# A change to a kernel

A Trainium2 kernel in Tile for eight cores. Each change is traced through the code before it is run; then its result is given, and at the end why.

## The inputs

From the reference program:

~~~python
D_MODEL = 1024
BATCH = 1
SEQ = 512
DEPTH = 1
GRID_W = 64
CTX_LEN = 256
NORM_EPS = 1e-6
ROPE_BASE = 10000.0
MASK_VALUE = -1e30
DA_HEADS = 4
DA_HEAD_DIM = 64
Q_BLOCK = 128
WA_HEADS = 8
WA_KV_HEADS = 2
WA_GROUP = WA_HEADS // WA_KV_HEADS
WA_HEAD_DIM = 64
WINDOW = 128
BAND_BLOCK = WINDOW
QA_COLS = DA_HEADS * 2 * DA_HEAD_DIM
KA_COLS = DA_HEADS * 2 * DA_HEAD_DIM
VA_COLS = DA_HEADS * 2 * DA_HEAD_DIM
QB_COLS = WA_HEADS * WA_HEAD_DIM
KB_COLS = WA_KV_HEADS * WA_HEAD_DIM
VB_COLS = WA_KV_HEADS * WA_HEAD_DIM
IN_COLS = QA_COLS + KA_COLS + VA_COLS + QB_COLS + KB_COLS + VB_COLS
SPLIT_POINTS = [QA_COLS, QA_COLS + KA_COLS, QA_COLS + KA_COLS + VA_COLS,
                QA_COLS + KA_COLS + VA_COLS + QB_COLS,
                QA_COLS + KA_COLS + VA_COLS + QB_COLS + KB_COLS]
DA_OUT = DA_HEADS * 2 * DA_HEAD_DIM
WA_OUT = WA_HEADS * WA_HEAD_DIM
MIX_WIDTH = DA_OUT + WA_OUT
N_EXPERTS = 32
TOP_K = 4
D_EXPERT = 1024
SWIGLU_LIMIT = 7.0
def setup_float32(seed: int = 0) -> dict:
    key = jax.random.key(0)
    ks = jax.random.split(key, 24)
    D, L, E, F = D_MODEL, DEPTH, N_EXPERTS, D_EXPERT
    nrm = lambda k, s: jax.random.normal(k, s, jnp.float32)
    return {
        "x": nrm(ks[0], (BATCH, SEQ, D)),
        "c": nrm(ks[1], (BATCH, D)),
        "ctx": nrm(ks[2], (BATCH, CTX_LEN, D)),
        "c_ctx": nrm(ks[3], (D,)),
        "w_mod": nrm(ks[4], (L, D, 6 * D)) * (0.5 * D ** -0.5),
        "b_mod": nrm(ks[5], (L, 6 * D)) * 0.02,
        "norm1_g": 1.0 + 0.05 * nrm(ks[6], (L, D)),
        "w_in": nrm(ks[7], (L, D, IN_COLS)) * D ** -0.5,
        "lam_q1": 0.1 * nrm(ks[8], (L, DA_HEAD_DIM)),
        "lam_k1": 0.1 * nrm(ks[9], (L, DA_HEAD_DIM)),
        "lam_q2": 0.1 * nrm(ks[10], (L, DA_HEAD_DIM)),
        "lam_k2": 0.1 * nrm(ks[11], (L, DA_HEAD_DIM)),
        "subln_g": 1.0 + 0.05 * nrm(ks[12], (L, 2 * DA_HEAD_DIM)),
        "sink": 0.5 * nrm(ks[13], (L, WA_HEADS)),
        "w_out": nrm(ks[14], (L, MIX_WIDTH, D)) * MIX_WIDTH ** -0.5,
        "norm2_g": 1.0 + 0.05 * nrm(ks[15], (L, D)),
        "w_router": nrm(ks[16], (L, D, E)) * D ** -0.5,
        "b_router": 0.01 * nrm(ks[17], (L, E)),
        "w_gate_up": nrm(ks[18], (L, E, D, 2 * F)) * D ** -0.5,
        "b_gate_up": 0.01 * nrm(ks[19], (L, E, 2 * F)),
        "w_down": nrm(ks[20], (L, E, F, D)) * F ** -0.5,
        "b_down": 0.01 * nrm(ks[21], (L, E, D)),
        "final_g": 1.0 + 0.05 * nrm(ks[22], (D,)),
    }
def setup_float32(seed=0):
    import zlib
    import numpy as np
    out = dict(_drawn_inputs(seed))
    spreads = {}
    factors = {'norm1_g': 4.751,
     'lam_q1': 3.79,
     'lam_k1': 26.336,
     'lam_q2': 64.0,
     'subln_g': 4.238,
     'sink': 8.0,
     'b_router': 19.688,
     'b_gate_up': 42.533,
     'b_down': 52.503,
     'lam_k2': 3.713,
     'norm2_g': 2.863}
    for name, (base, spread) in spreads.items():
        noise = np.random.default_rng([zlib.crc32(name.encode()), seed]).standard_normal(out[name].shape)
        drawn = base * np.exp(spread * noise) if base else spread * noise
        out[name] = __import__('jax').numpy.asarray(drawn.astype(out[name].dtype))
    for name, factor in factors.items():
        out[name] = (out[name] * factor).astype(out[name].dtype)
    return out
def setup_inputs():
    return {k: jnp.asarray(v).astype(jnp.bfloat16) for k, v in setup_float32(0).items()}
~~~

## The kernel

This version passes the check below. Parts that the changes do not touch are left out, as marked.

~~~python
import numpy as np
from concourse import mybir
import concourse.bass as bass
BF = mybir.dt.bfloat16
F16 = mybir.dt.float16
F32 = mybir.dt.float32
I32 = mybir.dt.int32
AX = ("core_a", "core_b", "hbm")
ALU = mybir.AluOpType
ACT = mybir.ActivationFunctionType
XAX = mybir.AxisListType.X
G8 = [list(range(8))]
PSUM = bass.MemoryType.PSUM
C = 128
EPS = 1e-6
def input_shard_spec():
    return {
        "w_gate_up": (None, AX, None, None),
        "w_down": (None, AX, None, None),
        "b_gate_up": (None, AX, None),
        "sink": (None, AX),
    }
def _rope_tables():
    nf = 16
    inv = (10000.0 ** (-np.arange(nf, dtype=np.float64) / nf)).astype(np.float32)
# ... lines 26 to 36 left out
def _rot_T():
    R = np.zeros((128, 128), np.float32)
    for m in range(128):
        if m % 32 < 16:
            R[m, m + 16] = -1.0
        else:
            R[m, m - 16] = 1.0
    return R.T.copy()
def kernel(tc, ins, outs):
# ... lines 46 to 58 left out
    V, S, P, T = nc.vector, nc.scalar, nc.gpsimd, nc.tensor
    dma = nc.sync.dma_start
    adma = nc.scalar.dma_start
    with tc.tile_pool(name="const", bufs=1) as cp, tc.tile_pool(name="wts", bufs=2) as wp:
        rowsA = cp.tile([16, 128], BF, name="rowsA")
        rowsM = cp.tile([2, 128], BF, name="rowsM")
        rowsB = cp.tile([30, 128], BF, name="rowsB")
        v8 = lambda t: t.rearrange("a (k p) -> (a k) p", p=128)
        ident_b = cp.tile([128, 128], BF, name="ident_b")
        epsc = cp.tile([128, 1], F32, name="epsc")
        V.memset(epsc[:], EPS)
        dummy = cp.tile([128, 2], F32, name="dummy")
# ... lines 71 to 74 left out
        onef = cp.tile([128, 128], F32, name="onef")
        V.memset(onef[:], 1.0)
        nhalf = cp.tile([128, 8], F32, name="nhalf")
        V.memset(nhalf[:], -0.5)
        ones_h = cp.tile([128, 128], F16, name="ones_h")
        V.memset(ones_h[:], 1.0)
        ones_b = cp.tile([1, 128], BF, name="ones_b")
        V.memset(ones_b[:], 1.0)
        mean_b = cp.tile([128, 2], BF, name="mean_b")
        V.memset(mean_b[:, 0:1], 1.0 / 128)
        V.memset(mean_b[:, 1:2], 1.0 / 1024)
        iota_h = cp.tile([128, 128], F16, name="iota_h")
        P.iota(iota_h[:], [[1, 128]], base=0, channel_multiplier=0, allow_small_or_imprecise_dtypes=True)
        ident_h = cp.tile([128, 128], F16, name="ident_h")
        ident_f = cp.tile([128, 128], F32, name="ident_f")
        cols = cp.tile([128, 48], F32, name="cols")
        sil = cp.tile([128, 16], F16, name="sil")
        mod1 = cp.tile([128, 16, 2], F32, name="mod1")
        mod2 = cp.tile([128, 32], F32, name="mod2")
        lamsink = cp.tile([128, 6], F32, name="lamsink")
        x2T = cp.tile([128, 8, 64], F32, name="x2T")
        ysend = cp.tile([128, 8, 64], F16, name="ysend")
        ysendb = cp.tile([64, 8, 64], F16, name="ysendb")
        yra = cp.tile([128, 8, 64], F16, name="yra")
        yrb = cp.tile([64, 8, 64], F16, name="yrb")
        xTo = cp.tile([128, 8, 64], BF, name="xTo")
        small = cp.tile([1, 4, 64], BF, name="small")
        snk = cp.tile([1, 1], BF, name="snk")
        rt = cp.tile([128, 1280], F16, name="rt")
# ... lines 104 to 107 left out
        cb = cp.tile([128, 256], BF, name="cb")
        ml_b = cb[:, 0:128]
        mr_b = cb[:, 128:256]
        woa = cp.tile([128, 4, 1024], BF, name="woa")
        wob = cp.tile([64, 8, 1024], BF, name="wob")
        wr = cp.tile([128, 8, 32], BF, name="wr")
        brb = cp.tile([1, 32], BF, name="brb")
        bdn = cp.tile([32, 1024], BF, name="bdn")
        bgr = cp.tile([32, 256], BF, name="bgr")
        gb = cp.tile([128, 2, 32], F32, name="gb")
        a2 = cp.tile([128, 8], F32, name="a2")
        wrf = cp.tile([128, 8, 32], F32, name="wrf")
        sln = cp.tile([128, 1], F32, name="sln")
        x1 = cp.tile([128, 8, 64], F32, name="x1")
        crow = cp.tile([64, 32], F32, name="crow")
        wr32 = cp.tile([128, 8, 32], F32, name="wr32")
        brf = cp.tile([1, 32], F32, name="brf")
        sh2 = mod2[:, 8:16]
        ring = {}
        def chunk(gate=None):
            i = len(ring)
            if i >= 48:
                return
            e, c = divmod(i, 12)
            t = wp.tile([128, 2048], BF, name="w", bufs=24)
            ring[i] = t
            if gate is not None:
                P.tensor_copy(t[0:1, 0:1], gate)
            if c < 8:
# ... lines 137 to 141 left out
        with tc.tile_pool(name="ph1", bufs=1) as p1:
            hxT = p1.tile([128, 8, 768], F16, name="hxT")
            wq = p1.tile([128, 8, 128], BF, name="wq")
            wk = p1.tile([128, 8, 128], BF, name="wk")
            wv = p1.tile([128, 8, 192], BF, name="wv")
            wm2 = p1.tile([128, 8, 512], BF, name="wm2")
            xo = p1.tile([64, 1024], BF, name="xo")
            p0c = tc.tile_pool(name="ph0", bufs=1)
            p0 = p0c.__enter__()
            wm1 = p0.tile([128, 8, 256], BF, name="wm1")
            x_sb = p0.tile([128, 6, 1024], BF, name="x_sb")
# ... lines 153 to 159 left out
            with tc.tile_pool(name="ps1", bufs=1, space=PSUM, reuse_waits="tile") as pp:
                V.tensor_copy(ident_h[:], ident_b[:])
                V.tensor_copy(ident_f[:], ident_b[:])
                pr = pp.tile([128, 16], BF, name="pr", tag="s", bufs=2)
                T.transpose(pr[:], rowsA[:, :], ident_b[0:16, 0:16])
                V.tensor_copy(cols[:, 0:16], pr[:])
                et = p0.tile([128, 16], F32, name="et")
# ... lines 167 to 171 left out
                pm = pp.tile([128, 2, 2], F32, name="pm", tag="s", bufs=2)
# ... lines 173 to 175 left out
                prm = pp.tile([128, 2], BF, name="prm", tag="t", bufs=5)
                T.transpose(prm[:], rowsM[:, :], ident_b[0:2, 0:2])
                V.tensor_copy(cols[:, 16:18], prm[:])
                ms1 = p0.tile([128, 2, 2], F32, name="ms1")
# ... lines 180 to 185 left out
                ss = p0.tile([128, 6], F32, name="ss")
                xn = p0.tile([128, 6, 1024], F16, name="xn")
                def sumsq(n, eng):
                    if eng is S:
                        S.activation(xn[:, n, :], x_sb[:, n, :], ACT.Square, accum_out=ss[:, n:n + 1])
                    else:
                        V.scalar_tensor_tensor(xn[:, n, :], x_sb[:, n, :], 1.0, x_sb[:, n, :], ALU.mult, ALU.mult,
                                               accum_out=ss[:, n:n + 1])
                def rstd(n):
                    V.tensor_scalar(ss[:, n:n + 2], ss[:, n:n + 2], 1.0 / 1024, EPS, ALU.mult, ALU.add)
                    P.tensor_tensor(ss[:, n:n + 2], ss[:, n:n + 2], nhalf[:, 0:2], ALU.pow)
                def scale(n, eng):
                    for m, e in zip((n, n + 1), eng):
                        if e is S:
                            S.activation(xn[:, m, :], x_sb[:, m, :], ACT.Copy, scale=ss[:, m:m + 1])
                        else:
                            V.tensor_scalar(xn[:, m, :], x_sb[:, m, :], ss[:, m:m + 1], None, ALU.mult)
                warm = pp.tile([128, 512], F32, name="warm", tag="w", bufs=1)
                def warmup(src, n):
                    for _ in range(n):
                        T.matmul(warm[:], ident_b[:], src, start=True, stop=True)
# ... lines 207 to 243 left out
                prb = pp.tile([128, 30], BF, name="prb", tag="s", bufs=2)
# ... lines 245 to 247 left out
                amod = p0.tile([128, 8, 2], F32, name="amod")
# ... lines 249 to 253 left out
                for k in range(8):
                    pt = pp.tile([128, 4, 128], F16, name="pt", tag="t", bufs=5)
# ... lines 256 to 262 left out
                for k in range(8):
                    pt = pp.tile([128, 2, 128], F16, name="ptc", tag="t", bufs=5)
# ... lines 265 to 272 left out
            pAc = tc.tile_pool(name="phA", bufs=1, reuse_waits="tile")
            pA = pAc.__enter__()
            q16 = pA.tile([128, 512], F16, name="q16")
            k16 = pA.tile([128, 512], F16, name="k16")
            qrA = pA.tile([128, 512], F16, name="qrA")
            qrB = pA.tile([128, 512], F16, name="qrB")
            P.memset(qrA[64:128, :], 0.0)
            P.memset(qrB[0:64, :], 0.0)
            v16 = pA.tile([128, 6, 192], F16, name="v16")
            kr = pA.tile([128, 768], F16, name="kr")
            nm = pA.tile([128, 8], F32, name="nm")
            sm = pA.tile([128, 8], F32, name="sm")
            with tc.tile_pool(name="ps2", bufs=1, space=PSUM, reuse_waits="tile") as pp:
                def rope(dst, src, tag):
                    rp = pp.tile([128, 512], F32, name="rp", tag=tag, bufs=1)
                    T.matmul(rp[:], rotT_h, src, start=True, stop=True)
                    t1 = pA.tile([128, 512], F32, name="t1", bufs=2)
                    t2 = pA.tile([128, 512], F32, name="t2", bufs=2)
                    P.tensor_tensor(t1[:], src, cos_h, ALU.mult)
                    V.tensor_tensor(t2[:], rp[:], sin_h, ALU.mult)
                    for d_, rs in dst:
                        V.tensor_tensor(d_[rs, :], t1[rs, :], t2[rs, :], ALU.add)
                def vproj(n):
                    pv = pp.tile([128, 512], F32, name="pv", tag="tp", bufs=2)[:, 0:384]
                    for u in range(2):
                        for k in range(8):
                            T.matmul(pv[:, u * 192:(u + 1) * 192], hxT[:, k, (n + u) * 128:(n + u + 1) * 128], wv[:, k, :],
                                     start=k == 0, stop=k == 7)
                    S.copy(v16[:, n:n + 2, :], pv.rearrange("p (u f) -> p u f", u=2))
                ps = pp.tile([128, 512], F32, name="psk", tag="tp", bufs=2)
# ... lines 303 to 305 left out
                ps = pp.tile([128, 512], F32, name="psq", tag="tp", bufs=2)
# ... lines 307 to 311 left out
                ps = pp.tile([128, 512], F32, name="psc", tag="tp", bufs=2)
# ... lines 313 to 320 left out
                ops_ = pp.tile([128, 512], F32, name="o", tag="o", bufs=1)
                def scores(i):
                    n = i % 4
                    st = pp.tile([128, 1024], F32, name="st", tag="s2", bufs=2)
# ... lines 325 to 340 left out
                def soft(i, st):
                    sc, nk, tiles = st
                    V.tensor_reduce(nm[:, i:i + 1], sc, XAX, ALU.max, negate=True)
                    Pm = pA.tile([128, 768], F16, name="Pm", bufs=3)
                    S.activation(Pm[:, 0:nk], sc, ACT.Exp, bias=nm[:, i:i + 1], accum_out=sm[:, i:i + 1])
                    return Pm, tiles
                def turn(i, st):
                    Pm, tiles = st
                    V.reciprocal(sm[:, i:i + 1], sm[:, i:i + 1])
                    dg = pA.tile([128, 128], F16, name="dg", bufs=3)
                    V.tensor_scalar(dg[:], ident_h[:], sm[:, i:i + 1], None, ALU.mult)
                    nt = len(tiles)
                    pT = pA.tile([128, 6, 128], F16, name="pT", bufs=3)
                    for g0 in range(0, nt, 4):
                        ge = min(nt, g0 + 4)
                        tp = pp.tile([128, 4, 128], F32, name="tp", tag="tp", bufs=2)
# ... lines 357 to 362 left out
                    return pT, tiles
                def values(i, st):
                    pT, tiles = st
                    n = i % 4
                    ops, dst, vsl = (ops_[0:64, :], ysendb, slice(128, 192)) if i < 4 else (ops_, ysend, slice(0, 128))
                    for t, kt in enumerate(tiles):
                        T.matmul(ops[:, n * 128:(n + 1) * 128], v16[:, kt, vsl], pT[:, t, :], start=t == 0, stop=t == len(tiles) - 1)
                    V.tensor_copy(dst[:, 2 * n:2 * n + 2, :].rearrange("p s t -> p (s t)"), ops[:, n * 128:(n + 1) * 128])
                def modulation2(j):
                    if j == 0:
                        prb = pp.tile([128, 30], BF, name="prb2", tag="m", bufs=1)
                        T.transpose(prb[:], rowsB[:, :], ident_b[0:30, 0:30])
                        V.tensor_copy(cols[:, 26:48], prb[:, 8:30])
                        md["p"] = pp.tile([128, 4], F32, name="pm2", tag="m", bufs=1)
                        md["s"] = pA.tile([128, 4], F32, name="ms2")
# ... lines 378 to 380 left out
                    if j < 3:
                        return
                    V.tensor_tensor(ms2[:], pm2[:], cols[:, 42:46], ALU.add)
                    with tc.collective(replica_groups=G8, shared_outs=[mod2[:]], sems=1) as cc:
                        inc = cc.remote_dma_broadcast_einops(
# ... lines 386 to 388 left out
                def extras():
                    po = pp.tile([128, 8, 64], BF, name="po", tag="m", bufs=1)
# ... lines 391 to 393 left out
                    lt = pA.tile([1, 2, 64], F32, name="lt")
                    sv = small[:].rearrange("o (a b) d -> o a b d", b=2)
                    V.tensor_tensor(lt[:], sv[:, :, 0, :], sv[:, :, 1, :], ALU.mult)
                    l2 = pA.tile([1, 2], F32, name="l2")
                    V.tensor_reduce(l2[:], lt[:], XAX, ALU.add)
                    S.activation(l2[:], l2[:], ACT.Exp)
                    ls = pA.tile([1, 6], F32, name="ls")
                    P.memset(ls[:], 0.0)
                    nl = pA.tile([1, 2], F32, name="nl")
                    V.tensor_tensor(nl[:, 0:1], l2[:, 1:2], l2[:, 0:1], ALU.subtract)
                    V.tensor_scalar(nl[:, 0:1], nl[:, 0:1], -0.2, None, ALU.add)
                    V.tensor_scalar(nl[:, 1:2], nl[:, 0:1], -1.0, None, ALU.mult)
                    V.tensor_tensor(nl[:, 1:2], nl[:, 1:2], nl[:, 0:1], ALU.max)
# ... lines 407 to 411 left out
                    pl = pp.tile([128, 6], F32, name="pl", tag="m", bufs=1)
                    T.matmul(pl[:], onef[0:1, :], ls[:], start=True, stop=True)
                    V.tensor_copy(lamsink[:], pl[:])
                    V.tensor_scalar(sln[:], cols[:, 46:47], 0.8, None, ALU.mult)
                    P.tensor_copy(wr32[:], wr[:])
                    P.tensor_copy(brf[:], brb[:])
                    pb = pp.tile([128, 2, 32], BF, name="pbias", tag="m", bufs=1)
                    T.transpose(pb[:, 0, :], bgr[:, 0:256:2], ident_b[0:32, 0:32])
                    T.transpose(pb[:, 1, :], bgr[:, 1:256:2], ident_b[0:32, 0:32])
                    V.tensor_copy(gb[:, 0, :], pb[:, 0, :])
                    V.tensor_scalar(gb[:, 1, :], pb[:, 1, :], 1.0, None, ALU.add)
                sts, exs, tts = {}, {}, {}
                sts[0] = scores(0)
                sts[1] = scores(1)
                vproj(4)
                for i in range(10):
# ... lines 428 to 441 left out
                    if i == 5:
# ... lines 443 to 445 left out
                        for _ in range(2):
                            chunk(yrb[0:1, 0, 0:1])
                with tc.collective(replica_groups=G8, shared_outs=[yra[:]], sems=1) as cc:
                    inc2 = cc.remote_dma_broadcast_einops(yra[:], ysend[:], remote_sem=cc.sems[0], rearrange="R p S f -> S p R f")
                    cc.wait_inc(cc.sems[0], inc2, acquire=[yra[:]])
                px = pp.tile([128, 8, 64], F32, name="px", tag="m", bufs=1)
                for k in range(8):
                    for h in range(8):
                        T.matmul(px[:, k, :], wob[:, h, k * 128:(k + 1) * 128], yrb[:, h, :], start=h == 0, stop=h == 7)
                for k in range(8):
                    S.activation(x1[:, k, :], px[:, k, :], ACT.Copy, scale=mod2[:, k:k + 1])
            pAc.__exit__(None, None, None)
        p3c = tc.tile_pool(name="ph3", bufs=1)
        p3 = p3c.__enter__()
        hx2all = p3.tile([128, 4, 1024], F16, name="hx2all")
        gall = p3.tile([128, 4, 4], F32, name="gall")
        frecv = p3.tile([128, 8, 4, 128], F16, name="frecv")
        gT = p3.tile([32, 64], F16, name="gT")
        fgd = p3.tile([128, 8, 128], BF, name="fgd")
        fgr = p3.tile([8, 128], BF, name="fgr")
        fgc = p3.tile([128, 8], F32, name="fgc")
        for _ in range(6):
            chunk(yra[0:1, 0, 0:1])
        with tc.tile_pool(name="ph2", bufs=1) as p2, tc.tile_pool(name="ps4", bufs=1, space=PSUM, reuse_waits="tile") as pp:
            pd = pp.tile([128, 2], F32, name="pd", tag="a", bufs=2)
            px2 = [pp.tile([128, 4, 64], F32, name="px2a", tag="b", bufs=1)]
            pcr = pp.tile([64, 32], F32, name="pcr", tag="l", bufs=1)
            px2.append(pp.tile([128, 4, 64], F32, name="px2b", tag="b2", bufs=1))
            warm = pp.tile([128, 512], F32, name="warm3", tag="w", bufs=1)
            shw = p2.tile([128, 8, 64], F32, name="shw")
            S.copy(shw[0:1, 0, 0:1], yra[0:1, 0, 0:1])
            S.copy(shw[:], sh2.unsqueeze(2).to_broadcast([128, 8, 64]))
            yv = yra[:].rearrange("p (h c) t -> p h c t", c=2)
            d1 = p2.tile([128, 4, 64], F32, name="d1")
            V.tensor_scalar(d1[:], yv[:, :, 1, :], lamsink[:, 1:2], None, ALU.mult)
            d = p2.tile([128, 4, 64], F32, name="d")
            V.scalar_tensor_tensor(d[:], yv[:, :, 0, :], lamsink[:, 0:1], d1[:], ALU.mult, ALU.add)
            dsq = p2.tile([128, 4, 64], BF, name="dsq")
            V.tensor_tensor(dsq[:], d[:], d[:], ALU.mult)
            for c in range(2):
                T.matmul(pd[:, c:c + 1], dsq[:, 2 * c:2 * c + 2, :].rearrange("p h t -> p (h t)"), mean_b[:, 0:1], start=True, stop=True)
            for k in range(8):
                T.matmul(pcr[:], shw[:, k, :], wr32[:, k, :], start=k == 0, stop=False)
            T.matmul(pcr[:], onef[0:1, 0:64], brf[:], start=False, stop=True)
            S.copy(crow[:], pcr[:])
            for _ in range(3):
                T.matmul(warm[:, 0:256], ident_b[:], dsq[:].rearrange("p h t -> p (h t)"), start=True, stop=True)
            rd = p2.tile([128, 2], F32, name="rd")
            V.tensor_scalar(rd[:], pd[:], lamsink[:, 4:5], 1e-36, ALU.add, ALU.max)
            P.tensor_tensor(rd[:], rd[:], nhalf[:, 0:2], ALU.pow)
            dgr = p2.tile([128, 2, 128], F32, name="dgr")
            V.tensor_scalar(dgr[:, 0, :], ident_f[:], rd[:, 0:1], None, ALU.mult)
            S.activation(dgr[:, 1, :], ident_f[:], ACT.Copy, scale=rd[:, 1:2])
            prd = pp.tile([128, 256], F32, name="prd", tag="a", bufs=2)
            T.matmul(prd[:], onef[:], dgr[:].rearrange("p c j -> p (c j)"), start=True, stop=True)
            ya = p2.tile([128, 4, 64], F16, name="ya")
            V.scalar_tensor_tensor(ya[:].rearrange("p h t -> p (h t)"), d[:].rearrange("p h t -> p (h t)"), sln[:], prd[:],
                                   ALU.mult, ALU.mult)
            x1b = p2.tile([128, 8, 64], F32, name="x1b")
            V.tensor_copy(x1b[0:1, 0, 0:1], ya[0:1, 0, 0:1])
            V.tensor_tensor(x1b[:], x1[:], xTo[:], ALU.add)
            V.tensor_scalar(a2[:], mod2[:, 16:24], 1.0, None, ALU.add)
            V.tensor_tensor(a2[:], a2[:], cols[:, 26:34], ALU.mult)
            V.tensor_tensor(wrf[:], wr32[:], a2[:].unsqueeze(2).to_broadcast([128, 8, 32]), ALU.mult)
            xsq = p2.tile([128, 8, 64], BF, name="xsq")
            for k in range(8):
                for h in range(4):
                    T.matmul(px2[k // 4][:, k % 4, :], woa[:, h, k * 128:(k + 1) * 128], ya[:, h, :], start=h == 0, stop=h == 3)
            pvr = pp.tile([64, 1], F32, name="pvr", tag="a", bufs=2)
            plg = pp.tile([64, 32], F32, name="plog", tag="l", bufs=1)
            ptrs = []
            for hh in range(2):
                ks = slice(hh * 4, hh * 4 + 4)
                V.tensor_tensor(x2T[:, ks, :], px2[hh][:], mod2[:, hh * 4:hh * 4 + 4].unsqueeze(2).to_broadcast([128, 4, 64]), ALU.mult)
                V.tensor_tensor(x2T[:, ks, :], x2T[:, ks, :], x1b[:, ks, :], ALU.add)
                S.activation(xsq[:, ks, :], x2T[:, ks, :], ACT.Square)
            for hh in range(2):
                for k in range(hh * 4, hh * 4 + 4):
                    T.matmul(pvr[:], xsq[:, k, :], mean_b[:, 1:2], start=k == 0, stop=k == 7)
                ptr = pp.tile([64, 512], F32, name="ptr", tag="c", bufs=2)
# ... lines 526 to 528 left out
            for k in range(8):
                T.matmul(plg[:], x2T[:, k, :], wrf[:, k, :], start=k == 0, stop=k == 7)
            r2 = p2.tile([64, 1], F32, name="r2")
            V.tensor_scalar(r2[:], pvr[:], EPS, None, ALU.add)
            P.tensor_tensor(r2[:], r2[:], nhalf[0:64, 0:1], ALU.pow)
            hx2t = p2.tile([64, 1024], F16, name="hx2t")
            S.activation(hx2t[:, 0:512], ptrs[0][:], ACT.Copy, scale=r2[:])
            S.activation(hx2t[:, 512:1024], ptrs[1][:], ACT.Copy, scale=r2[:])
            lg = p2.tile([64, 32], F32, name="lg")
            V.scalar_tensor_tensor(lg[:], plg[:], r2[:], crow[:], ALU.mult, ALU.add)
            m8 = p2.tile([64, 8], F32, name="m8")
            V.max(m8[:], lg[:])
            sel = p2.tile([64, 32], F32, name="sel")
            V.tensor_scalar(sel[:], lg[:], m8[:, 3:4], None, ALU.is_ge)
            nmx = p2.tile([64, 1], F32, name="nmx")
            V.tensor_scalar(nmx[:], m8[:, 0:1], -1.0, None, ALU.mult)
            ex = p2.tile([64, 32], F32, name="ex")
            S.activation(ex[:], lg[:], ACT.Exp, bias=nmx[:])
            S.activation(dummy[0:64, 1:2], ex[:, 0:1], ACT.Sigmoid)
            gs = p2.tile([64, 1], F32, name="gs")
            ex2 = p2.tile([64, 32], F32, name="ex2")
            V.scalar_tensor_tensor(ex2[:], ex[:], 1.0, sel[:], ALU.mult, ALU.mult, accum_out=gs[:])
            V.reciprocal(gs[:], gs[:])
            gsend = p2.tile([64, 32], F32, name="gsend")
# ... lines 553 to 563 left out
            pgt = pp.tile([32, 64], F32, name="pgt", tag="a", bufs=2)
            T.transpose(pgt[:], gsend[:], ident_f[0:64, 0:64])
            V.tensor_copy(gT[:], pgt[:])
            wrm = p2.tile([128, 512], BF, name="wrm")
            V.memset(wrm[:], 0.0)
            for src, n in ((sel, 4), (gsend, 2)):
                V.tensor_copy(wrm[0:1, 0:1], src[0:1, 0:1])
                for _ in range(n):
                    T.matmul(warm[:], ident_b[:], wrm[:], start=True, stop=True)
        P.tensor_copy(fgr[0:1, 0:1], gall[0:1, 0, 0:1])
        dma(out=fgr[:], in_=ins["final_g"][:].rearrange("(k p) -> k p", p=128))
        while len(ring) < 24:
            chunk(gall[0:1, 0, 0:1])
        sel4 = p3.tile([128, 4, 4], F16, name="sel4")
        V.tensor_scalar(sel4[:], gall[:], 0.0, None, ALU.is_gt)
        g16 = p3.tile([128, 4, 4], F16, name="g16")
        V.tensor_copy(g16[:], gall[:])
        pos = p3.tile([128, 4, 4], F32, name="pos")
        cnt = p3.tile([128, 4], F32, name="cnt")
        off = p3.tile([128, 4, 4], F32, name="off")
        with tc.tile_pool(name="ps5", bufs=1, space=PSUM) as pp:
            pc = pp.tile([128, 16], F32, name="pc")
            T.matmul(pc[:], tri_h, sel4[:].rearrange("p q e -> p (q e)"), start=True, stop=False)
            for q in range(3):
                T.matmul(pc[:, 4 * q + 4:16].rearrange("p (q e) -> p q e", e=4), ones_h[:],
                         sel4[:, q:q + 1, :].to_broadcast([128, 3 - q, 4]), start=False, stop=q == 2)
            V.tensor_scalar(off[:], sel4[:], -4096.0, 4096.0, ALU.mult, ALU.add)
            V.tensor_tensor(pos[:].rearrange("p q e -> p (q e)"), pc[:], off[:].rearrange("p q e -> p (q e)"), ALU.add)
        pMc = tc.tile_pool(name="phM", bufs=1, reuse_waits="tile")
        pM = pMc.__enter__()
        fsend = [pM.tile([128, 8, 128], F16, name=f"fsend{i}") for i in range(4)]
        def prep(pp, e):
            Sm = pM.tile([128, 4, C], F16, name="Sm", bufs=2)
            for q in range(4):
                V.tensor_scalar(Sm[:, q, :], iota_h[:, 0:C], pos[:, q, e:e + 1], None, ALU.is_equal)
            XT = pM.tile([128, 8, C], F16, name="XT", bufs=2)
            for hh in range(2):
                px = pp.tile([128, 4, C], F32, name="pxt", tag="x", bufs=2)
                for k in range(4):
                    kk = hh * 4 + k
                    for q in range(4):
                        T.matmul(px[:, k, :], hx2all[:, q, kk * 128:(kk + 1) * 128], Sm[:, q, :], start=q == 0, stop=q == 3)
                for k in range(4):
                    kk = hh * 4 + k
                    if k % 2:
                        V.tensor_scalar(XT[:, kk, :], px[:, k, :], a2[:, kk:kk + 1], sh2[:, kk:kk + 1], ALU.mult, ALU.add)
                    else:
                        S.activation(XT[:, kk, :], px[:, k, :], ACT.Identity, bias=sh2[:, kk:kk + 1], scale=a2[:, kk:kk + 1])
            return Sm, XT
        def prep2(pp, e, Sm):
            pg = pp.tile([C, 512], F16, name="pg", tag="y", bufs=3)
            for q in range(4):
                T.transpose(pg[:, q * 128:(q + 1) * 128], Sm[:, q, :], ident_h[:])
            Ge = pM.tile([C, 512], F16, name="Ge", bufs=5)
            S.copy(Ge[:].rearrange("s (r q t) -> s q r t", r=8, q=4),
                   pg[:].rearrange("s (q r t) -> s q r t", q=4, r=8))
            pgs = pp.tile([C, 1], F32, name="pgs", tag="y", bufs=3)
            for q in range(4):
                T.matmul(pgs[:], Sm[:, q, :], g16[:, q, e:e + 1], start=q == 0, stop=q == 3)
            gsl = pM.tile([C, 1], F32, name="gsl", bufs=2)
            V.tensor_copy(gsl[:], pgs[:])
            return Ge, gsl
        def gate_up_j(pp, wt, XT, b0, b1, dst):
            wv_ = wt[:].rearrange("p (k f) -> p k f", k=8)
            ph = pp.tile([128, 2, C], F32, name="ph", tag="h", bufs=3)
            for u in range(2):
                for k in range(8):
                    T.matmul(ph[:, u, :], wv_[:, k, u:256:2], XT[:, k, :], start=k == 0, stop=k == 7)
            g = pM.tile([128, C], F32, name="g", bufs=3)
            sg = pM.tile([128, C], F32, name="sg", bufs=3)
            ln = pM.tile([128, C], F32, name="ln", bufs=3)
            V.tensor_scalar(g[:], ph[:, 0, :], b0, 7.0, ALU.add, ALU.min)
            S.activation(sg[:], g[:], ACT.Sigmoid, scale=1.702)
            V.tensor_scalar(ln[:], ph[:, 1, :], b1, -6.0, ALU.add, ALU.max)
            P.tensor_tensor(g[:], g[:], sg[:], ALU.mult)
            V.scalar_tensor_tensor(dst, ln[:], 8.0, g[:], ALU.min, ALU.mult)
        def down(pp, wts, aT, gsl, nxt):
            ye = pM.tile([C, 1024], F16, name="ye", bufs=5)
            pys = [pp.tile([C, 512], F32, name=f"py{hh}", tag="y", bufs=3) for hh in range(2)]
            for j in range(8):
                wd = wts(j // 2)[:].rearrange("p (k f) -> p k f", k=2)
                for hh in range(2):
                    T.matmul(pys[hh][:], aT[:, j, :], wd[:, j % 2, hh * 512:(hh + 1) * 512], start=j == 0, stop=j == 7)
                if j % 2:
                    nxt()
            for hh in range(2):
                S.activation(ye[:, hh * 512:(hh + 1) * 512], pys[hh][:], ACT.Copy, scale=gsl[:])
            return ye
        def scatter(pp, res, ks=range(8), tag="y"):
            n = len(res)
            pfs = {}
            for k in ks:
                pfs[k] = pp.tile([128, 512], F32, name="pf", tag=tag, bufs=3)
                for i, (Ge, ye) in enumerate(res[:-1]):
                    T.matmul(pfs[k][:], ye[:, k * 128:(k + 1) * 128], Ge[:], start=i == 0, stop=False)
            Ge, ye = res[-1]
            for k in ks:
                T.matmul(pfs[k][:], ye[:, k * 128:(k + 1) * 128], Ge[:], start=n == 1, stop=True)
                dst = fsend[k // 2][:, :, (k % 2) * 64:(k % 2) * 64 + 64]
                V.tensor_tensor(dst, pfs[k][:].rearrange("p (s t) -> p s t", s=8), dst, ALU.add)
        res = []
        with tc.tile_pool(name="ps6", bufs=1, space=PSUM, reuse_waits="tile") as pp:
            Sm, XT = prep(pp, 0)
            pcn = pp.tile([128, 4], F32, name="pcn", tag="y", bufs=3)
            for q in range(4):
                T.matmul(pcn[:], ones_h[:], sel4[:, q, :], start=q == 0, stop=q == 3)
            V.tensor_copy(cnt[:], pcn[:])
            nb = p3.tile([128, 5], F32, name="nb")
            nbi = p3.tile([128, 5], I32, name="nbi")
            gt = p3.tile([128, 4], F32, name="gt")
            V.tensor_reduce(nb[:, 4:5], cnt[:], XAX, ALU.max)
            V.tensor_scalar(nb[:, 0:4], cnt[:], float(C), None, ALU.is_gt)
            for i in range(2, (511 // C) + 1):
                V.tensor_scalar(gt[:], cnt[:], float(C * i), None, ALU.is_gt)
                V.tensor_tensor(nb[:, 0:4], nb[:, 0:4], gt[:], ALU.add)
            V.tensor_copy(nbi[:], nb[:])
            for e in range(4):
                aT = pM.tile([128, 8, C], F16, name="aT", bufs=2)
                for j in range(8):
                    gate_up_j(pp, ring[e * 12 + j], XT, gb[:, 0, e * 8 + j:e * 8 + j + 1], gb[:, 1, e * 8 + j:e * 8 + j + 1], aT[:, j, :])
                    chunk()
                Sm0 = Sm
                if e < 3:
                    Sm, XT = prep(pp, e + 1)
                Ge, gsl = prep2(pp, e, Sm0)
                if e == 1:
                    for i in range(4):
                        V.tensor_copy(fsend[i][0:1, 0, 0:1], aT[0:1, 0, 0:1])
                        V.memset(fsend[i][:], 0.0)
                    pfg = pp.tile([128, 8], BF, name="pfg", tag="y", bufs=3)
                    T.transpose(pfg[:], fgr[:], ident_b[0:8, 0:8])
# ... lines 695 to 697 left out
                if e == 3:
                    rv = nc.values_load(nbi[0:1, 4:5], min_val=0, max_val=512)
                    with tc.If(rv > C):
                        with tc.For_i(0, 4, 1) as ev:
                            n_e = nc.values_load(nbi[0:1, 0:1], min_val=0, max_val=511 // C)
                            with tc.For_i(0, n_e, 1):
                                V.tensor_scalar(pos[:, :, 0:1], pos[:, :, 0:1], -float(C), None, ALU.add)
                                Smf, XTf = prep(pp, 0)
                                Gef, gslf = prep2(pp, 0, Smf)
                                aTf = pM.tile([128, 8, C], F16, name="aT", bufs=2)
                                wgu = ins["w_gate_up"][0].rearrange("e (k p) f -> p e k f", p=128)
                                with tc.For_i(0, 8, 1) as jv:
                                    wt = pM.tile([128, 2048], BF, name="fw", bufs=1)
                                    dma(out=wt[:].rearrange("p (o k f) -> p o k f", o=1, k=8),
                                        in_=wgu[:, bass.ds(ev, 1), :, bass.ds(jv * 256, 256)])
                                    bj = pM.tile([128, 2, 1], F32, name="bj", bufs=1)
                                    V.tensor_copy(bj[:], gb[:, :, bass.ds(jv, 1)])
                                    gate_up_j(pp, wt, XTf, bj[:, 0, :], bj[:, 1, :], aTf[:, bass.ds(jv, 1), :].rearrange("p o t -> p (o t)"))
                                wdn = ins["w_down"][0].rearrange("e (k p) f -> p e k f", p=128)
                                def dnw(i):
                                    if i not in got:
                                        wt = pM.tile([128, 2048], BF, name="fw", bufs=1)
                                        dma(out=wt[:].rearrange("p (o k f) -> p o k f", o=1, k=2),
                                            in_=wdn[:, bass.ds(ev, 1), 2 * i:2 * i + 2, :])
                                        got[i] = wt
                                    return got[i]
                                got = {}
                                one = [(Gef, down(pp, dnw, aTf, gslf, lambda: None))]
                                for k in range(8):
                                    scatter(pp, one, [k])
                            rot = pM.tile([128, 64], F32, name="rot", bufs=1)
# ... lines 729 to 735 left out
                            rotb = pM.tile([128, 2, 32], F32, name="rotb", bufs=1)
                            V.tensor_copy(rotb[:], gb[:])
                            V.tensor_copy(gb[:, :, 0:24], rotb[:, :, 8:32])
                res.append((Ge, down(pp, lambda i: ring[e * 12 + 8 + i], aT, gsl, chunk)))
            scatter(pp, res, range(3), "h")
            for k in range(3, 8):
                scatter(pp, res, [k], "h")
            with tc.collective(replica_groups=G8, shared_outs=[frecv[:]], sems=4) as cc:
                incs = [cc.remote_dma_broadcast_einops(frecv[:, :, i, :], fsend[i][:], remote_sem=cc.sems[i],
                                                       rearrange="R p S f -> S p R f") for i in range(4)]
                for i in range(4):
                    cc.wait_inc(cc.sems[i], incs[i], acquire=[frecv[:, :, i, :]])
        pMc.__exit__(None, None, None)
        with tc.tile_pool(name="ph4", bufs=1, reuse_waits="tile") as p4, tc.tile_pool(name="ps8", bufs=1, space=PSUM, reuse_waits="tile") as pp:
            oall = p4.tile([64, 8, 1024], BF, name="oall")
            x3 = p4.tile([128, 8, 64], F16, name="x3")
            xsq = p4.tile([128, 8, 64], BF, name="xsq3")
            ot = p4.tile([64, 1024], BF, name="ot")
            pms = pp.tile([64, 1], F32, name="pms")
            ptrs = [pp.tile([64, 512], F32, name=f"pto{h}") for h in range(2)]
            def summed(i):
                pm = pp.tile([128, 2, 64], F32, name="pmo", tag="pmo", bufs=2)
                for r in range(8):
                    T.matmul(pm[:].rearrange("p k t -> p (k t)"), ident_h[:], frecv[:, r, i, :], start=r == 0, stop=False)
                for kk in range(2):
                    T.matmul(pm[:, kk, :], bdn[:, (2 * i + kk) * 128:(2 * i + kk + 1) * 128], gT[:], start=False, stop=kk == 1)
                for kk in range(2):
                    k = 2 * i + kk
                    V.scalar_tensor_tensor(x3[:, k, :], pm[:, kk, :], mod2[:, 24 + k:25 + k], x2T[:, k, :], ALU.mult, ALU.add)
                S.activation(xsq[:, 2 * i:2 * i + 2, :], x3[:, 2 * i:2 * i + 2, :], ACT.Square)
            def turned(i):
                for k in (2 * i, 2 * i + 1):
                    T.matmul(pms[:], xsq[:, k, :], mean_b[:, 1:2], start=k == 0, stop=k == 7)
                for k in (2 * i, 2 * i + 1):
                    T.matmul(ptrs[k // 4][:, (k % 4) * 128:(k % 4) * 128 + 128], x3[:, k, :], fgd[:, k, :], start=True, stop=True)
            for i in range(4):
                summed(i)
# ... lines 773 to 775 left out
            r3 = p4.tile([64, 1], F32, name="r3")
# ... lines 777 to 790 left out
~~~

## The check

Each version is built for the chip and then run in the instruction-level simulator with its race detector on. The run must end, and the outputs must be finite and agree with the reference within bounds. A version can fail by a data race, a semaphore race, a deadlock, NaN or inf, wrong values, a read of memory that it has not written, or a refusal by the build. The simulator fills memory that was never written with NaN and refuses most reads of bytes that still belong to an earlier tile. Tile gives a tile its slot at its first write; tiles of one tag take their slots in the order in which the code first writes them, while other ready work may be reordered; a deadlock over slots is found when the kernel is built.

## Change 1, to the kernel above

~~~diff
--- before.py
+++ after.py
@@ -120,7 +120,6 @@
         sln = cp.tile([128, 1], F32, name="sln")
         x1 = cp.tile([128, 8, 64], F32, name="x1")
         crow = cp.tile([64, 32], F32, name="crow")
-        wr32 = cp.tile([128, 8, 32], F32, name="wr32")
         brf = cp.tile([1, 32], F32, name="brf")
         sh2 = mod2[:, 8:16]
         ring = {}
@@ -413,7 +412,6 @@
                     T.matmul(pl[:], onef[0:1, :], ls[:], start=True, stop=True)
                     V.tensor_copy(lamsink[:], pl[:])
                     V.tensor_scalar(sln[:], cols[:, 46:47], 0.8, None, ALU.mult)
-                    P.tensor_copy(wr32[:], wr[:])
                     P.tensor_copy(brf[:], brb[:])
                     pb = pp.tile([128, 2, 32], BF, name="pbias", tag="m", bufs=1)
                     T.transpose(pb[:, 0, :], bgr[:, 0:256:2], ident_b[0:32, 0:32])
@@ -469,12 +467,9 @@
         with tc.tile_pool(name="ph2", bufs=1) as p2, tc.tile_pool(name="ps4", bufs=1, space=PSUM, reuse_waits="tile") as pp:
             pd = pp.tile([128, 2], F32, name="pd", tag="a", bufs=2)
             px2 = [pp.tile([128, 4, 64], F32, name="px2a", tag="b", bufs=1)]
-            pcr = pp.tile([64, 32], F32, name="pcr", tag="l", bufs=1)
+            pcr = pp.tile([2, 32], F32, name="pcr", tag="l", bufs=1)
             px2.append(pp.tile([128, 4, 64], F32, name="px2b", tag="b2", bufs=1))
             warm = pp.tile([128, 512], F32, name="warm3", tag="w", bufs=1)
-            shw = p2.tile([128, 8, 64], F32, name="shw")
-            S.copy(shw[0:1, 0, 0:1], yra[0:1, 0, 0:1])
-            S.copy(shw[:], sh2.unsqueeze(2).to_broadcast([128, 8, 64]))
             yv = yra[:].rearrange("p (h c) t -> p h c t", c=2)
             d1 = p2.tile([128, 4, 64], F32, name="d1")
             V.tensor_scalar(d1[:], yv[:, :, 1, :], lamsink[:, 1:2], None, ALU.mult)
@@ -484,11 +479,7 @@
             V.tensor_tensor(dsq[:], d[:], d[:], ALU.mult)
             for c in range(2):
                 T.matmul(pd[:, c:c + 1], dsq[:, 2 * c:2 * c + 2, :].rearrange("p h t -> p (h t)"), mean_b[:, 0:1], start=True, stop=True)
-            for k in range(8):
-                T.matmul(pcr[:], shw[:, k, :], wr32[:, k, :], start=k == 0, stop=False)
-            T.matmul(pcr[:], onef[0:1, 0:64], brf[:], start=False, stop=True)
-            S.copy(crow[:], pcr[:])
-            for _ in range(3):
+            for _ in range(8):
                 T.matmul(warm[:, 0:256], ident_b[:], dsq[:].rearrange("p h t -> p (h t)"), start=True, stop=True)
             rd = p2.tile([128, 2], F32, name="rd")
             V.tensor_scalar(rd[:], pd[:], lamsink[:, 4:5], 1e-36, ALU.add, ALU.max)
@@ -506,13 +497,12 @@
             V.tensor_tensor(x1b[:], x1[:], xTo[:], ALU.add)
             V.tensor_scalar(a2[:], mod2[:, 16:24], 1.0, None, ALU.add)
             V.tensor_tensor(a2[:], a2[:], cols[:, 26:34], ALU.mult)
-            V.tensor_tensor(wrf[:], wr32[:], a2[:].unsqueeze(2).to_broadcast([128, 8, 32]), ALU.mult)
+            V.tensor_tensor(wrf[:], wr[:], a2[:].unsqueeze(2).to_broadcast([128, 8, 32]), ALU.mult)
             xsq = p2.tile([128, 8, 64], BF, name="xsq")
             for k in range(8):
                 for h in range(4):
                     T.matmul(px2[k // 4][:, k % 4, :], woa[:, h, k * 128:(k + 1) * 128], ya[:, h, :], start=h == 0, stop=h == 3)
             pvr = pp.tile([64, 1], F32, name="pvr", tag="a", bufs=2)
-            plg = pp.tile([64, 32], F32, name="plog", tag="l", bufs=1)
             ptrs = []
             for hh in range(2):
                 ks = slice(hh * 4, hh * 4 + 4)
@@ -526,6 +516,19 @@
                 ptrs.append(ptr)
                 for k in range(4):
                     T.transpose(ptr[:, k * 128:(k + 1) * 128], x2T[:, hh * 4 + k, :], ident_f[:])
+            shl = p2.tile([128, 8, 2], BF, name="shl")
+            V.tensor_copy(shl[0:1, 0, 0:1], ya[0:1, 0, 0:1])
+            V.tensor_copy(shl[:, :, 0], sh2)
+            V.tensor_tensor(shl[:, :, 1], sh2, shl[:, :, 0], ALU.subtract)
+            for k in range(8):
+                T.matmul(pcr[:], shl[:, k, :], wr[:, k, :], start=k == 0, stop=k == 7)
+            crow2 = p2.tile([2, 32], F32, name="crow2")
+            S.copy(crow2[:], pcr[:])
+            pcb = pp.tile([64, 32], F32, name="pcb", tag="l", bufs=1)
+            T.matmul(pcb[:], onef[0:2, 0:64], crow2[:], start=True, stop=False)
+            T.matmul(pcb[:], onef[0:1, 0:64], brf[:], start=False, stop=True)
+            S.copy(crow[:], pcb[:])
+            plg = pp.tile([64, 32], F32, name="plog", tag="l", bufs=1)
             for k in range(8):
                 T.matmul(plg[:], x2T[:, k, :], wrf[:, k, :], start=k == 0, stop=k == 7)
             r2 = p2.tile([64, 1], F32, name="r2")
@@ -592,13 +595,13 @@
         pMc = tc.tile_pool(name="phM", bufs=1, reuse_waits="tile")
         pM = pMc.__enter__()
         fsend = [pM.tile([128, 8, 128], F16, name=f"fsend{i}") for i in range(4)]
-        def prep(pp, e):
+        def prep(pp, e, tag="x", bufs=2):
             Sm = pM.tile([128, 4, C], F16, name="Sm", bufs=2)
             for q in range(4):
                 V.tensor_scalar(Sm[:, q, :], iota_h[:, 0:C], pos[:, q, e:e + 1], None, ALU.is_equal)
             XT = pM.tile([128, 8, C], F16, name="XT", bufs=2)
             for hh in range(2):
-                px = pp.tile([128, 4, C], F32, name="pxt", tag="x", bufs=2)
+                px = pp.tile([128, 4, C], F32, name="pxt", tag=tag, bufs=bufs)
                 for k in range(4):
                     kk = hh * 4 + k
                     for q in range(4):
@@ -623,9 +626,9 @@
             gsl = pM.tile([C, 1], F32, name="gsl", bufs=2)
             V.tensor_copy(gsl[:], pgs[:])
             return Ge, gsl
-        def gate_up_j(pp, wt, XT, b0, b1, dst):
+        def gate_up_j(pp, wt, XT, b0, b1, dst, tag="h"):
             wv_ = wt[:].rearrange("p (k f) -> p k f", k=8)
-            ph = pp.tile([128, 2, C], F32, name="ph", tag="h", bufs=3)
+            ph = pp.tile([128, 2, C], F32, name="ph", tag=tag, bufs=3)
             for u in range(2):
                 for k in range(8):
                     T.matmul(ph[:, u, :], wv_[:, k, u:256:2], XT[:, k, :], start=k == 0, stop=k == 7)
@@ -649,18 +652,16 @@
             for hh in range(2):
                 S.activation(ye[:, hh * 512:(hh + 1) * 512], pys[hh][:], ACT.Copy, scale=gsl[:])
             return ye
-        def scatter(pp, res, ks=range(8), tag="y"):
-            n = len(res)
-            pfs = {}
-            for k in ks:
-                pfs[k] = pp.tile([128, 512], F32, name="pf", tag=tag, bufs=3)
-                for i, (Ge, ye) in enumerate(res[:-1]):
-                    T.matmul(pfs[k][:], ye[:, k * 128:(k + 1) * 128], Ge[:], start=i == 0, stop=False)
-            Ge, ye = res[-1]
-            for k in ks:
-                T.matmul(pfs[k][:], ye[:, k * 128:(k + 1) * 128], Ge[:], start=n == 1, stop=True)
-                dst = fsend[k // 2][:, :, (k % 2) * 64:(k % 2) * 64 + 64]
-                V.tensor_tensor(dst, pfs[k][:].rearrange("p (s t) -> p s t", s=8), dst, ALU.add)
+        pfs = {}
+        def part(pp, res, k, tag="h", bufs=3, last=False):
+            pfs[k] = pp.tile([128, 512], F32, name="pf", tag=tag, bufs=bufs)
+            for i, (Ge, ye) in enumerate(res):
+                T.matmul(pfs[k][:], ye[:, k * 128:(k + 1) * 128], Ge[:], start=i == 0, stop=last and i == len(res) - 1)
+        def fin(k, one=None):
+            if one is not None:
+                T.matmul(pfs[k][:], one[1][:, k * 128:(k + 1) * 128], one[0][:], start=False, stop=True)
+            dst = fsend[k // 2][:, :, (k % 2) * 64:(k % 2) * 64 + 64]
+            V.tensor_tensor(dst, pfs[k][:].rearrange("p (s t) -> p s t", s=8), dst, ALU.add)
         res = []
         with tc.tile_pool(name="ps6", bufs=1, space=PSUM, reuse_waits="tile") as pp:
             Sm, XT = prep(pp, 0)
@@ -696,13 +697,15 @@
                     for k in range(8):
                         P.tensor_scalar(fgd[:, k, :], ident_b[:], fgc[:, k:k + 1], None, ALU.mult)
                 if e == 3:
+                    for k in range(3):
+                        part(pp, res, k)
                     rv = nc.values_load(nbi[0:1, 4:5], min_val=0, max_val=512)
                     with tc.If(rv > C):
                         with tc.For_i(0, 4, 1) as ev:
                             n_e = nc.values_load(nbi[0:1, 0:1], min_val=0, max_val=511 // C)
                             with tc.For_i(0, n_e, 1):
                                 V.tensor_scalar(pos[:, :, 0:1], pos[:, :, 0:1], -float(C), None, ALU.add)
-                                Smf, XTf = prep(pp, 0)
+                                Smf, XTf = prep(pp, 0, "y", 3)
                                 Gef, gslf = prep2(pp, 0, Smf)
                                 aTf = pM.tile([128, 8, C], F16, name="aT", bufs=2)
                                 wgu = ins["w_gate_up"][0].rearrange("e (k p) f -> p e k f", p=128)
@@ -712,7 +715,7 @@
                                         in_=wgu[:, bass.ds(ev, 1), :, bass.ds(jv * 256, 256)])
                                     bj = pM.tile([128, 2, 1], F32, name="bj", bufs=1)
                                     V.tensor_copy(bj[:], gb[:, :, bass.ds(jv, 1)])
-                                    gate_up_j(pp, wt, XTf, bj[:, 0, :], bj[:, 1, :], aTf[:, bass.ds(jv, 1), :].rearrange("p o t -> p (o t)"))
+                                    gate_up_j(pp, wt, XTf, bj[:, 0, :], bj[:, 1, :], aTf[:, bass.ds(jv, 1), :].rearrange("p o t -> p (o t)"), "y")
                                 wdn = ins["w_down"][0].rearrange("e (k p) f -> p e k f", p=128)
                                 def dnw(i):
                                     if i not in got:
@@ -724,7 +727,8 @@
                                 got = {}
                                 one = [(Gef, down(pp, dnw, aTf, gslf, lambda: None))]
                                 for k in range(8):
-                                    scatter(pp, one, [k])
+                                    part(pp, one, k, "y", 3, True)
+                                    fin(k)
                             rot = pM.tile([128, 64], F32, name="rot", bufs=1)
                             V.tensor_copy(rot[:, 0:16].rearrange("p (q e) -> p q e", q=4), pos[:])
                             V.tensor_copy(pos[:, :, 0:3], rot[:, 0:16].rearrange("p (q e) -> p q e", q=4)[:, :, 1:4])
@@ -737,9 +741,13 @@
                             V.tensor_copy(rotb[:], gb[:])
                             V.tensor_copy(gb[:, :, 0:24], rotb[:, :, 8:32])
                 res.append((Ge, down(pp, lambda i: ring[e * 12 + 8 + i], aT, gsl, chunk)))
-            scatter(pp, res, range(3), "h")
-            for k in range(3, 8):
-                scatter(pp, res, [k], "h")
+            for k in (3, 4):
+                part(pp, res[:3], k, "x", 2)
+            for k in range(5):
+                fin(k, res[3])
+            for k in range(5, 8):
+                part(pp, res, k, last=True)
+                fin(k)
             with tc.collective(replica_groups=G8, shared_outs=[frecv[:]], sems=4) as cc:
                 incs = [cc.remote_dma_broadcast_einops(frecv[:, :, i, :], fsend[i][:], remote_sem=cc.sems[i],
                                                        rearrange="R p S f -> S p R f") for i in range(4)]
~~~

### Trace

1. The hunks in order.
 - `wr32` goes from the const pool, and so does its `P.tensor_copy(wr32[:], wr[:])`.
 - `pcr` in ps4 shrinks from [64,32] to [2,32] (tag "l", bufs=1). `shw` and its two copies go.
 - The old `pcr` matmuls and the old `crow` copy go. The warm loop runs 8 times instead of 3.
 - `wrf` now reads `wr`. The `plg` tile call moves down.
 - New: `shl` [128,8,2] BF, `crow2` [2,32] F32, `pcb` [64,32] F32 (tag "l").
 - `prep` and `gate_up_j` take a tag. Their defaults are "x" with bufs 2, and "h".
 - `scatter` becomes `part` and `fin`, and the dictionary `pfs` moves out of the function.
 - At e == 3, `part` runs for k = 0..2 before the `If`. The fallback's prep, gate_up and part use tag "y".
 - The tail uses tag "x" for k = 3, 4, then `fin` for k = 0..4, then `part` and `fin` for k = 5..7.

2. Is `wr` legal in place of `wr32`? `V.tensor_tensor(wrf[:], wr[:], a2[:].unsqueeze(2).to_broadcast([128, 8, 32]), ALU.mult)` reads one bf16 and one fp32 input, both in SBUF from partition 0. VectorE computes in fp32 internally, as the Trainium skill says of that engine, and bf16 to fp32 is exact. `wr` was the source of the removed copy, so it is loaded, and Tile tracks its write. No printed reader of `wr32` is left. This closes.

3. The new shift row. `V.tensor_copy(shl[:, :, 0], sh2)` writes eight rounded values at step 2. The subtraction writes the remainders to `shl[:, :, 1]`. The probe write into `shl[0:1, 0, 0:1]` is overwritten by the full column. Both columns, 8 + 8 elements per partition, are written before the matmul reads `shl[:, k, :]`, a [128,2] operand.
 The output is [2,32] and matches `pcr`. Flags run start at k = 0, stop at k = 7. `sh2` is mod2[:, 8:16], which the removed `shw` copy also read. Is precision lost? Two bf16 parts carry about 16 bits, and `wr` is bf16, so the error in `crow` is near 1e-5 relative. That closes as a small perturbation.

4. `pcb`: `onef[0:2, 0:64]` has K = 2 and M = 64, and `crow2` is [2,32], so both rows are summed. The second matmul adds `brf` with K = 1, start=False, stop=True, over the same 64 partitions. Both operands are fp32. `onef` is all ones and rows 0 and 1 exist. Legal.

5. Tag "l" has one slot. First writes come in the order `pcr`, `pcb`, `plg`. `pcr` frees after `S.copy(crow2[:], pcr[:])`, before the first `pcb` matmul. `pcb` frees after `S.copy(crow[:], pcb[:])`, before `plg`. Does ScalarE wait on something behind these? The Square activations precede them and depend on `px2`; the `hx2t` activations come later. No cycle. Banks in ps4: a 2, b 1, l 1, b2 1, w 1, c 2, in all 8. This is unchanged.

6. Removed `shw`: its read of `yra` only delayed the copy, and Tile still orders the remaining `yra` readers, such as `d1`. The 8 warm matmuls write `warm[:, 0:256]`, each with start and stop, and `ident_b` and `dsq` feed them. Nothing printed reads `warm`. Closed.

7. Banks in ps6: x 2 + y 3 + h 3 = 8. `pf` is 512 fp32, 2 KiB, one bank. The new tags add no bank. `prep(pp, 0, "y", 3)` keeps the same bufs for "y". The x calls use 2 and the h calls 3, so the counts agree.

8. First trip at e == 3: `for k in range(3): part(pp, res, k)`. Here `res` holds three pairs (e = 0, 1, 2). Call the new tiles H0, H1, H2, one per "h" slot. Three matmuls go into each, start at i = 0, no stop, since `last` is False. The e = 3 `gate_up_j` tiles were written and read earlier, so the three h slots can come free. After this, pfs = {0:H0, 1:H1, 2:H2}.

9. Next, the body of `with tc.If(rv > C)` is traced by Python whether or not the branch is taken at run time. It contains `for k in range(8):` with `part(pp, one, k, "y", 3, True)` and `fin(k)`. The first line of `part` is `pfs[k] = pp.tile([128, 512], F32, name="pf", tag=tag, bufs=bufs)`. `pfs` is now the one dictionary outside the function, where `scatter` used to make its own. Do the entries of step 8 survive? Trips:
 - k = 0: pfs[0] becomes Y0 and H0 is lost from the dictionary.
 - k = 1: pfs[1] becomes Y1.
 - k = 2: pfs[2] becomes Y2.
 - k = 3..7: Y3 to Y7 are put in.
 After the `If`, pfs[0..2] are Y0, Y1, Y2.

10. The tail. `for k in (3, 4): part(pp, res[:3], k, "x", 2)` renews entries 3 and 4. `for k in range(5): fin(k, res[3])` starts at k = 0 with `T.matmul(pfs[k][:], one[1][...], one[0][:], start=False, stop=True)`. pfs[0] is Y0, a tile first written inside the fallback loops. So Y0, Y1 and Y2 gain accessors after the `If`: the matmul and the add into `fsend`. H0, H1 and H2 have no reader at all, so the three experts' sums for k = 0..2 are dropped. Entries 3 and 4 are right, and 5..7 are renewed by `part(pp, res, k, last=True)`.

11. What do the late accesses do to slots? A tile's release depends on all its accessors, so Y0, Y1 and Y2 cannot be released before their tail `fin` calls. Tag "y" has bufs=3. Y0, Y1 and Y2 take the three slots in turn. Y3 must be first written at k = 3 in the same loop and needs a slot of tag "y". None is free until `fin(0, res[3])`, which comes after the `If`. The `If` is scheduled as one discrete unit, so the tail cannot be moved before Y3's write.

12. The same holds outside the branch. `res.append((Ge, down(...)))` at e = 3 takes two "y" tiles for `pys`, and `fin(0, res[3])` needs that `ye`. So `pys` waits for Y0, and Y0's last access waits for `pys`. That is a cycle of slots, met when the build allocates them.

13. The other places: `fin` for k = 3, 4 in "x" uses two slots, free since the last `prep` at e = 2. The accumulation there is start at i = 0, then res[3] with stop, in one bank per tile. k = 5..7 in "h" use four pairs. These are sound.

14. Weighing. The certain fault is the overwritten pfs[0..2]. It holds on every schedule, taken branch or not. Its first consequence is at build: Y3 waits for a slot that only a later use of Y0 frees. Were the build to let those accesses by, k = 0..2 would read a bank of another tile or give wrong sums, but that comes later. The forecast is a deadlock over "y" slots found by the build.

Verdict before the run: it deadlocks (chance of passing: 3 in 100).

### Result

The version deadlocked.

~~~text
concourse.bass_interp.DeadlockException: Deadlock detected!
Tile pf_2541 (needed by I-2542, InstMatmult from kernel.py::659) is waiting for a slot of tag 'y' of pool 'ps6' (bufs=3); all of that tag's slots are held by pf_2532, pf_2535, pf_2538.
If the tiles on a line above must be live at the same time, raise bufs= for their tag or give some of them another tag.
Core 0, ins I-2543, InstTensorTensor from kernel.py::664 deadlocked waiting for instruction I-2542, InstMatmult from kernel.py::659 to complete in instruction I-2543
Core 0, ins I-2545, InstMatmult from kernel.py::659 deadlocked waiting for instruction I-2542, InstMatmult from kernel.py::659 to start in instruction I-2545
Core 0, ins I-2546, InstTensorTensor from kernel.py::664 deadlocked waiting for instruction I-2545, InstMatmult from kernel.py::659 to complete in instruction I-2546
Core 0, ins I-2548, InstMatmult from kernel.py::659 deadlocked waiting for instruction I-2545, InstMatmult from kernel.py::659 to start in instruction I-2548
Core 0, ins I-2552, InstTensorTensor from kernel.py::664 deadlocked waiting for instru
~~~

## Trying a fix

Steps 9 to 11 found this: pf_2532, pf_2535 and pf_2538 are Y0, Y1 and Y2, and pf_2541 is Y3, refused a "y" slot (bufs=3). A repair must hand the tail H0, H1 and H2; saving and restoring `pfs` around the fallback loop does so.

~~~diff
--- before.py
+++ after.py
@@ -727,7 +727,9 @@
                                 got = {}
                                 one = [(Gef, down(pp, dnw, aTf, gslf, lambda: None))]
+                                kept = dict(pfs)
                                 for k in range(8):
                                     part(pp, one, k, "y", 3, True)
                                     fin(k)
+                                pfs.update(kept)
                             rot = pM.tile([128, 64], F32, name="rot", bufs=1)
                             V.tensor_copy(rot[:, 0:16].rearrange("p (q e) -> p q e", q=4), pos[:])
~~~

Each fallback tile is now last used by its own `fin(k)`, so three "y" slots rotate, and the tail closes the sums in H0, H1 and H2. Those keep all three "h" slots across the `If`, where only "y" is used. The "Ge" and "ye" tags peak at five live tiles, equal to bufs=5. The remaining risk is a fault hidden behind the deadlock, such as in the split shift row; it looks small. Chance of passing: 88 in 100.

The patched version passed the check.

The check passed, so the deadlock is gone; the run does not show whether the fallback branch was taken, and the patched version was not run on a chip. The patch cures the fault: the tail closes the open sums in "h", and nothing of the change is given up. The forecast's "peak at five live tiles" holds for "Ge" only; "ye" peaks at four, three in `res` and one more. By the code, separate keys or a separate dictionary for the fallback would also leave H0 to H2 in place.

## Why change 1 failed

An entry of `pfs` names whichever tile was stored last when Python traces the code, and a branch is traced whether or not it is taken. A tile is released only after all its accessors, so a later use through a replaced entry prolongs the wrong tile's life. Before the change `scatter` made its own `pfs` at each call, and each tile's last use lay inside that call.

On a chip. The build stops while the instructions are being ordered, so no program exists and nothing reaches a chip.

The trace in hindsight. The forecast of a deadlock was right, by the right cause. Steps 9 to 11 decided it, and they hold. Step 12's second cycle, through `pys` at e = 3, is not in the printed part of the message and was not run as a separate case. The lost sums in H0 to H2 (step 10) come from the same overwritten keys, and the patched version no longer has them. Its pass also bears out, for the simulator, the readings of `shl`, `pcb`, the "l" slot and the "x" and "h" tails in steps 3 to 5 and 13.

To carry over. When a dictionary of tiles moves out of a helper and some entries stay open across other code that uses it, list every key that this code writes. A conditional block counts too, because Tile code in a branch is traced even if not taken. Then check that each later use picks up the tile it means: a use through a replaced key holds the wrong tile's slot and leaves the intended tile without its reader.
